# A change to a kernel

A Trainium2 kernel in raw Bass. Each change is traced through the code before it is run; then its result is given, and at the end why.

## The inputs

From the reference program:

~~~python
D_MODEL = 1024
BATCH = 1
SEQ = 256
DEPTH = 2
N_A_LAYERS = (DEPTH + 1) // 2
N_B_LAYERS = DEPTH - N_A_LAYERS
HEAD_DIM = 64
MEM_HEADS = 4
MEM_WIDTH = MEM_HEADS * HEAD_DIM
PRIMARY_WIDTH = D_MODEL - MEM_WIDTH
B_HEADS = PRIMARY_WIDTH // HEAD_DIM
CONV_CH = PRIMARY_WIDTH
CONV_WIDTH = 31
D_FF = 256 * ((8 * D_MODEL // 3 + 255) // 256)
MOBA_BLOCK = 256
MOBA_TOPK = 3
Q_CHUNK = 16
ROPE_THETA = 500000.0
ROPE_DIM = HEAD_DIM // 4
EPS = 1e-6
DEPTH_2 = 1
N_HEADS_A = 4
HEAD_DIM_A = 64
W_A = N_HEADS_A * 2 * HEAD_DIM_A
N_HEADS_B = 4
HEAD_DIM_B = D_MODEL // 8
W_B = N_HEADS_B * HEAD_DIM_B
CONV_W = 4
Q_BLOCK = 128
MLSTM_CHUNK = 64
N_IN = 4 * W_A + 5 * W_B + 2 * N_HEADS_B + 2 * D_MODEL
_drawn_inputs = setup_inputs
def setup_inputs(seed=0):
    out = dict(first_inputs(seed))
    for name, value in second_inputs(seed + 1).items():
        if name != "x":
            out[name + "_2"] = value
    return out
def setup_inputs(seed=0):
    import zlib
    import numpy as np
    out = dict(_drawn_inputs(seed))
    spreads = {}
    factors = {'ffn1_norm_g': 7.608,
     'mix_norm_g': 7.482,
     'mem_norm_g': 8.0,
     'mem_q_norm_g': 8.0,
     'mem_k_norm_g': 8.0,
     'ffn2_norm_g': 8.0,
     'a_ln_g': 48.816,
     'a_ln_b': 41.936,
     'kv_norm_g': 35.354,
     'k_norm_g': 35.449,
     'b_q_norm_g': 40.296,
     'norm_a_2': 197.76,
     'a_dw_bias': 8.0,
     'norm_pre_2': 8.0,
     'norm_post_2': 64.0,
     'b_if_2': 8.0,
     'conv_qk_2': 56.433,
     'lambda_qk_2': 8.0,
     'norm_b_2': 64.0,
     'w_a_2': 2.699,
     'w_b_2': 6.522}
    for name, (base, spread) in spreads.items():
        noise = np.random.default_rng([zlib.crc32(name.encode()), seed]).standard_normal(out[name].shape)
        drawn = base * np.exp(spread * noise) if base else spread * noise
        out[name] = __import__('jax').numpy.asarray(drawn.astype(out[name].dtype))
    for name, factor in factors.items():
        out[name] = (out[name] * factor).astype(out[name].dtype)
    return out
~~~

## The kernel

This version passes the check below. Parts that the changes do not touch are left out, as marked.

~~~python
from contextlib import ExitStack
import concourse.bass as bass
import numpy as np
from concourse import mybir
F32 = mybir.dt.float32
F32R = mybir.dt.float32r
BF16 = mybir.dt.bfloat16
I32 = mybir.dt.int32
ALU = mybir.AluOpType
ACT = mybir.ActivationFunctionType
AX = mybir.AxisListType.X
D = 1024
# ... lines 13 to 19 left out
SLOT = 1024
# ... lines 21 to 26 left out
SLOTS = 403
# ... lines 28 to 73 left out
    def __init__(self, sem, events, by=1):
        self.sem, self.by = sem, by
# ... lines 76 to 78 left out
    def now(self, event):
        assert self.events[self.n] == event, (self.events[self.n], event)
        self.n += 1
        return self.sem, self.by
    def at(self, event):
        return self.sem, self.value[event]
# ... lines 85 to 107 left out
    def ffn(which, l, mid=None):
# ... lines 109 to 159 left out
def buffers(nc, ctx):
    B = Space()
    def sb(name, shape, dt=F32, c=ctx):
        return c.enter_context(nc.sbuf_tensor(name, shape, dt))
    B.psum = ctx.enter_context(nc.psum_tensor("psum", [128, 8, 512], F32))
    B.bank = [B.psum[:, i, :] for i in range(8)]
    B.raw = sb("raw", [128, RAW, SLOT])
    B.whi = sb("whi", [128, SPLIT, SLOT + BESIDE], F32R)
    B.wlo = sb("wlo", [128, SPLIT, SLOT + BESIDE], F32R)
    B.acc = sb("acc", [128, 512])
    B.sqb = sb("sqb", [128, 2, 512])
    B.rowr = sb("rowr", [128, 2, S])
    B.identb = sb("identb", [128, 128], BF16)
# ... lines 173 to 176 left out
    B.maskb = sb("maskb", [128, 128], BF16)
    B.ident4 = sb("ident4", [128, 32])
    B.mhalf = sb("mhalf", [128, 16])
    x1, r1 = activations(1)
    B.x = [x0, x1]
    B.xh, B.xl = ([x[:, :, e, :] for x in (x0, x1)] for e in range(2))
    B.rh, B.rl = ([x[:, :, e, :] for x in (r0, r1)] for e in range(2))
    B.first = sb("first", [128, 80 + 8 * S])
    B.gcol = B.first[:, 0:80].rearrange("p (k g) -> p k g", k=8)
    B.hT = B.first[:, 80:80 + 8 * S].rearrange("p (k n) -> p k n", k=8)
    B.ident = sb("ident", [128, 128])
    B.ones = sb("ones", [128, 128])
    B.upper = sb("upper", [128, 128])
    B.alib = sb("alib", [128, 2, 4, S], BF16)
    B.hg = sb("hg", [128, 6, 64])
    B.small = sb("small", [128, 320])
    B.kTm = [sb(f"kTm{i}", [128, 2, S]) for i in range(2)]
    B.mkv2 = sb("mkv2", [128, 2, 2, 512])
    B.mkv = [B.mkv2[:, 0], B.mkv2[:, 1]]
    B.htmp = sb("htmp", [128, 2, 512])
    B.kblocks = [v.rearrange("p (a k t j) -> p a k t j", a=4, k=2, t=2) for v in (flat(B.kTm[1][:]), B.htmp[:, 0])]
# ... lines 198 to 209 left out
    B.mem = sb("memt", [128, 8, S], F32, mm)
    B.memr = B.mkv2[:].rearrange("p l t n -> p l (t n)")
    F0 = ffn_space(0)
    A = B.a = Space()
    mm.close()
    mx = ExitStack()
    A.taps = sb("taps", [128, 6, 35], F32, mx)
    A.tap4 = sb("tap4", [128, 4, 6, 8], F32, mx)
    A.w4 = sb("w4", [128, 5, 1024], F32, mx)
    A.hc = sb("hc", [128, 6, 32 + S], F32, mx)
    A.h4 = sb("h4", [128, 4, 4, 28 + S], F32, mx)
    A.cv = sb("cv", [128, 6, S], F32, mx)
    A.ln1 = sb("ln1", [128, 128], F32, mx)
    A.diag = sb("diag", [128, 2, 128], F32, mx)
    A.sg = sb("sgm", [128, 2, 512], F32, mx)
    A.gr = sb("grm", [128, 2, 512], F32, mx)
    A.qm = B.sqb[:, 0, :].rearrange("p (t n) -> p t n", t=2)
    A.sq = B.sqb[:, 1, :].rearrange("p (t n) -> p t n", t=2)
    A.qTm = B.acc[:].rearrange("p (k n) -> p k n", k=2)
    A.pbuf = [flat(B.htmp[:]), flat(A.sg[:])]
    A.ptbuf = [flat(A.gr[:]), flat(B.htmp[:])]
    mx.close()
    F1 = ffn_space(1)
    M = B.b = Space()
    kv = ExitStack()
    M.kT = sb("kT", [128, 6, S], F32, kv)
    M.vn = sb("vn", [128, 2, 768], F32, kv)
    M.cs = sb("cs", [128, 2, 2, 8], F32, kv)
    M.posi = sb("posi", [128, 2, 1], I32, kv)
    M.posf = sb("posf", [128, 2], F32, kv)
    M.freq = sb("freq", [128, 8], F32, kv)
    M.ang = sb("ang", [128, 2, 2, 8], F32, kv)
    M.rd = sb("rd", [128, 2, 2, 8], F32, kv)
    sb("even", [128, 20], F32, kv)
    F2 = ffn_space(2)
    mx = ExitStack()
    M.kn = sb("kn", [128, 2, 768], F32, mx)
    M.qn = sb("qn", [128, 2, D], F32, mx)
    M.rtmp = sb("rtmp1", [128, 2, 4, 96], F32, mx)
    M.qT = sb("qT", [128, 8, S], F32, mx)
    M.att = sb("att1", [128, 2, D], F32, mx)
    M.sq = M.att
    M.pbuf = [M.qn[:, 0, :], M.qn[:, 1, :], sb("pb1", [128, D], F32, mx), M.att[:, 0, :]]
    M.rwide = M.rtmp[:].rearrange("p t a b -> p (t a b)").rearrange("p (b n) -> p b n", n=S)
    M.kblocks = flat(M.qT[:])[:, 0:1536].rearrange("p (a k t j) -> p a k t j", a=4, k=6, t=2)
    M.obuf = M.att[:, 1, :].rearrange("p (b n) -> p b n", b=4)
    M.ptbuf = [flat(M.kn[:])[:, 0:D], sb("pt1", [128, D], F32, mx)]
    mx.close()
    kv.close()
    F3 = ffn_space(3)
    B.ffn = [F0, F1, F2, F3]
    T = B.t = Space()
    mx = ExitStack()
    T.va = sb("va", [128, 2, 512], F32, mx)
    T.vb = sb("vb", [128, 2, 512], F32, mx)
    T.zob = sb("zob", [128, 3, 2, 512], F32, mx)
    T.qk = sb("qk", [128, 8, 3 + S], F32, mx)
    T.qkc = sb("qkc", [128, 8, S], F32, mx)
    T.aq = sb("aq", [128, 8, S], F32, mx)
    T.ak = sb("ak", [128, 4, S], F32, mx)
    T.lam = sb("lam", [128, 8], F32, mx)
    T.gt = sb("gt", [128, 2, 8], F32, mx)
    T.gates = sb("gates", [128, 2, 64], F32, mx)
    T.bif = sb("bif", [128, 8], F32, mx)
    T.oa = sb("oa", [128, 2, 512], F32, mx)
    T.ob = sb("ob", [128, 2, 512], F32, mx)
    T.pbuf = sb("pb2", [128, 3, 512], F32, mx)
    T.ptbuf = sb("pt2", [128, 2, 256], F32, mx)
    T.wide = [flat(B.hT[:, 0:4, :]), flat(B.hT[:, 4:8, :]), flat(T.pbuf[:])[:, 0:1024]]
    T.wideT = [flat(T.ptbuf[:]), flat(T.pbuf[:])[:, 1024:1536]]
    T.ctap = T.ptbuf[:, 1, 0:32].rearrange("p (k t) -> p k t", t=4)
    T.lamr = T.ptbuf[:, 0, :].rearrange("p (a d) -> p a d", a=4)
    T.ga = flat(T.qk[:])[:, 0:2048].rearrange("p (a b) -> p a b", b=S)
    T.gb = T.aq
    T.nab = T.va
    T.gw = B.mkv2[:].rearrange("p l t n -> p (l t n)")[:, 0:256].rearrange("p (k n) -> p k n", k=8)
    T.blocks = [t.rearrange("p (q j) -> p q j", j=32)
                for t in (B.htmp[:, 0], B.htmp[:, 1], flat(B.kTm[0][:]), flat(B.kTm[1][:]))]
    T.xrow = [B.mkv2[:, t].rearrange("p t n -> p (t n)") for t in range(2)]
    mx.close()
    return B
def signals(nc, ctx):
    s = Space()
    def sig(name, events, by=1):
        return Signal(ctx.enter_context(nc.semaphore(name)), events, by)
    def steps(name):
        return Steps(ctx.enter_context(nc.semaphore(name)))
    T2 = range(2)
    P4 = range(4)
    ffn_pairs = [(f, p) for f in range(4) for p in range(PAIRS)]
    h_pairs = [(v, p) for v in range(7) for p in P4]
# ... lines 301 to 307 stand in the diff
    s.ld_pos, s.ld_ctap, s.ld_lam = sig("ld_pos", ["all"], 16), sig("ld_ctap", ["all"], 16), sig("ld_lam", ["all"], 16)
    s.ld_bif, s.ld_na, s.ld_nb = sig("ld_bif", ["all"], 16), sig("ld_na", ["all"], 16), sig("ld_nb", ["all"], 16)
    s.ld_gnp = sig("ld_gnp", ["all"], 16)
    s.ld_taps, s.ld_tap4 = sig("ld_taps", ["all"], 16), sig("ld_tap4", ["all"], 16)
    s.k_blocks = sig("mem_k_blocks_turned", T2)
    s.ld_kT = [sig(f"mem_kT{l}_moved", range(16), 16) for l in T2]
    s.kn_blocks = sig("moba_k_blocks_turned", T2)
    s.st_kn, s.ld_kn = sig("moba_k_out", range(8), 16), sig("moba_k_in", P4, 16)
    s.x_blocks = sig("x_blocks_turned", range(4))
    s.ld_rows = sig("x_rows_moved", range(16), 16)
    s.st_hc = sig("st_conv_in", range(3), 16)
    s.ld_h4 = sig("ld_conv_in", [(p, j) for p in range(3) for j in P4], 16)
    s.out_sp = sig("out_sp", range(2), 16)
    s.out_act = sig("out_act", range(2), 16)
    s.w4_first = sig("conv_weights_first", CONV_PE[:1])
    s.consts = sig("consts", ["ones", "ident", "upper", "identb", "mask", "half", "alib", "ident4"])
    s.fills = sig("fills", ["hc", "freq", "qk"])
    s.rstd = sig("rstd", [("n", 0), ("mem", 0), ("mem", 1), ("k0", 0), ("k0", 1), ("n", 1), ("qm", 0),
                          ("qm", 1), "ln", ("n", 2), ("k1", 0), ("k1", 1), ("n", 3), ("n", 4), ("kn", 0), ("kn", 1),
                          ("q", 0), ("q", 1), ("n", 5), ("n", 6), "ya", ("yb", 0), ("yb", 1),
                          ("out", 0)])
    s.pool_step = steps("pool_step")
    s.used = sig("slot_used", range(OUT2 + 4))
    s.pe_norm = sig("pe_norm", [(n, w) for n in range(7) for w in ("stat", "row") if w == "stat" or n in NORM_ROWS])
    s.pe_T = sig("pe_T", [(g, t, 0) for g in ("ya", "yb") for t in T2])
    s.pe_a = sig("pe_mix_a", ["qT", "mean", "var", "row"])
    s.pe_conv = sig("pe_conv", CONV_PE)
    s.pe_b = sig("pe_mix_b", [("qT", t, i) for t in T2 for i in T2])
    s.pe_c = sig("pe_mix_c", ["gt", "F"])
    s.zo0 = sig("zo_first_tile", range(3))
    s.att_s = sig("att_scores", jobs + jobs2)
    s.att_t = sig("att_turned", jobs + jobs2)
    s.att_v = sig("att_values", jobs + jobs2)
    s.tail = sig("out_sums", TAIL)
    s.hi = sig("w_hi", range(SLOTS))
    s.hi0 = sig("first_hi", range(2))
    gens = [("f0", c) for c in range(8)]
    gens += [(g, c) for g in ("mem0", "mem1") for c in range(8)]
    gens += [("m0", c) for c in range(8)]
    gens += [("o0", t, 0) for t in T2] + [("o0", c) for c in LN_ORDER]
    gens += [("f1", c) for c in range(8)]
    gens += [(g, 2 * p + j) for p in P4 for g in ("kv", "f2") for j in T2]
    gens += [("q", c) for c in range(8)]
    gens += [(g, c) for g in ("f3", "w2") for c in range(8)]
    gens += [(g, t, 0) for g in ("ya", "yb") for t in T2]
    gens += [("mg", c) for c in range(4)]
    s.x_hi = sig("x_hi", gens)
    s.x_lo = sig("x_lo", gens)
    s.recip_turned = sig("att_recip_turned", range(8))
    s.recip_wide = sig("att_recip_wide", range(8))
    s.o_hi, s.o_lo = sig("att_hi", range(8)), sig("att_lo", range(8))
    s.row = sig("norm_row", NORM_ROWS)
    s.sq = sig("squares", h_pairs)
    s.silu = sig("ffn_silu", ffn_pairs)
    s.g_hi = sig("ffn_hi", ffn_pairs)
    s.msq = sig("mem_squares", T2)
    s.a_sig = sig("conv_gate", range(3))
    s.cv_act = sig("conv_pe_out", CONV_PE)
    s.qm = sig("qm_rows", T2)
    s.kv = sig("mem_kv_rows", [(l, t) for l in T2 for t in T2])
    s.qT0 = sig("qT_mem", ["all"])
    s.mem_p = sig("mem_p", jobs[0:2])
    s.mem_pd = sig("mem_p_dve", ["half"])
    s.exp = sig("att_exp", jobs + jobs2)
    s.pt_act = sig("att_pT_act", jobs + jobs2)
    s.ln_sq = sig("ln_squares", range(6))
    s.hsq = sig("head_squares", [(k, t) for k in ("k0", "k1") for t in T2] + [("kn", t) for t in T2]
                + [(g, t) for t in T2 for g in ("q0", "q1")])
    s.sin = sig("rotary_sin", ["all"])
    s.rows_act = sig("rows_act", [("kn", 0), ("kn", 1), ("vn", 0), ("vn", 1)])
    s.qTb = sig("qT_moba", [(0, 0), (0, 1), (1, 0)])
    s.qTd = sig("qT_moba_dve", [(1, 1)])
    s.tap0 = sig("conv4_tap0", range(4))
    s.c_act = sig("mix_c_act", ["lam", "ln", ("qk", 0), ("qk", 1)])
    s.v_act = sig("v_rows_act", ["vb", "va"])
    s.ysq = sig("y_squares", [(k, j) for k in ("a", "b") for j in range(8)])
    s.zo_act = sig("zo_act", range(2))
    s.z_fn = sig("zo_fn", [1, 0, 2])
    s.expF = sig("mlstm_floor", P4)
    s.gab_act = sig("gab_sigmoid", range(4))
# ... lines 388 to 391 left out
    s.lo0 = sig("first_lo", ["half"])
# ... lines 393 to 419 left out
    s.rows_dve = sig("rows_dve", [(g, t) for t in T2 for g in ("q1", "q0")] + [("vn", 0), ("vn", 1)])
# ... lines 421 to 427 left out
    s.y = sig("y_rows", [(k, t) for k in ("ya", "yb") for t in T2])
# ... lines 429 to 431 left out
    s.fin = sig("out_rows", [(t, j) for t in T2 for j in T2])
    s.dve_step = steps("dve_step")
    return s
def conv_weights(B, c):
    A = B.a
    return (A.w4[:, CONV_PE.index(c), :].rearrange("p (g m n) -> p g m n", g=4, m=8), wide(A.tap4[:, :, c, :], 3, 32),
            wide(wide(B.ident4[:], 1, 8), 1, 4))
def tensor_engine(nc, B, s):
# ... lines 440 to 450 left out
        for n, (at, b) in enumerate(NORM):
# ... lines 452 to 484 left out
    def first_slots(x, banks):
        for slot in range(4):
            side(slot)
            h, l = weights(slot, 4, 256)
            for i in range(4):
# ... lines 490 to 498 left out
                if slot == 0 and i % 2:
                    pe.wait_ge(*(s.lo.at(0) if i == 3 else s.lo0.at("half")))
# ... lines 501 to 768 left out
    def mem_turn(i):
        pe.wait_ge(*s.mem_p.at(("a", i)))
        if i:
            pe.wait_ge(*s.mem_pd.at("half"))
# ... lines 773 to 1107 left out
def scalar_engine(nc, B, A, s):
# ... lines 1109 to 1113 left out
    def split_to(upto):
        while splits[0] <= min(upto, SLOTS - 1):
            i = splits[0]
            n = plan[i][2], plan[i][4]
            act.wait_ge(*s.w[i % RAW].at(i))
            if i >= SPLIT:
                act.wait_ge(*s.used.at(i - SPLIT))
            act.copy(held(hi_slot(B, i), *n), held(B.raw[:, i % RAW, :], *n)).then_inc(*s.hi.now(i))
            splits[0] += 1
    def use(slot, cap=SLOTS):
        side(slot)
        split_to(min(slot + AHEAD, cap))
    def side(slot):
        for n, (at, b) in enumerate(NORM):
            if slot == at + 2 and n in NORM_ROWS:
                norm_row(n, b)
        if slot == 5:
            first_loads()
        if slot == 12:
            mem_squares()
        if 14 <= slot < 22:
            mem_cols(0, slot - 14)
        if slot == MKV0 + 4:
            mem_rows(0, MKV0 + 3, 4)
        if slot in (34, 36):
            mem_key_squares(0, (slot - 34) // 2, B.sqb)
        if 36 <= slot < 44:
            mem_cols(1, slot - 36)
        if slot in (FFN[1] + 8, FFN[1] + 10):
            mem_key_squares(1, (slot - FFN[1] - 8) // 2, B.htmp)
        if slot == FFN[2]:
            act.wait_ge(*s.used.at(FFN[2] - 1))
            act.dma_start(MB.posi[:], A["positions"][0].rearrange("(t p o) -> p t o", p=128, o=1),
                          allow_slow_non_contiguous=True).then_inc(*s.ld_pos.now("all"))
        if slot == FFN[2] + 12:
            act.wait_ge(*s.ang.at("all"))
            act.activation(MB.cs[:], MB.ang[:], ACT.Sin).then_inc(*s.sin.now("all"))
    def norm_row(n, b):
        act.wait_ge(*s.pe_norm.at((n, "row")))
        act.copy(B.rowr[:, (n + 1) % 2, :], bank[b][:, 128:384]).then_inc(*s.row.now(n))
    def squares(v, p):
        pair = flat(hT[:, 2 * p:2 * p + 2, :])
        if p == 0:
            if v > 0:
                act.wait_ge(*s.h.at((v, 0)))
                act.wait_ge(*s.pe_norm.at((v - 1, "stat")))
            out = B.acc[:]
        elif (v, p) == (0, 3):
            out = B.htmp[:, 0, :]
        else:
            if p == 3:
                act.wait_ge(*s.acc.at((v, 1)))
            elif v > 0:
                act.wait_ge(*s.acc.at((v - 1, 3)))
            out = B.sqb[:, p % 2, :]
        act.activation(out, pair, ACT.Square).then_inc(*s.sq.now((v, p)))
    def prep(v, p, targets):
        if p == 0 and v > 0:
            squares(v, p)
        if v > 0 and p > 0:
            act.wait_ge(*s.h.at((v, p)))
        for gen, gi, x in targets:
            for c in (2 * p, 2 * p + 1):
                act.activation(x[:, c, :], hT[:, c, :], ACT.Copy, scale=gcol[:, c, gi:gi + 1]).then_inc(
                    *s.x_hi.now((gen, c)))
        if p > 0 and v > 0:
            squares(v, p)
    def turned(gen, tt, n, x, d0, banks):
        for i, c in enumerate(range(0, n, 4)):
            m = min(4, n - c)
            act.wait_ge(*s.pe_T.at((gen, tt, i)))
            act.copy(x[:, d0 + c:d0 + c + m, tt * 128:(tt + 1) * 128],
                     bank[banks[i % len(banks)]][:, 0:m * 128].rearrange("p (k n) -> p k n", k=m)).then_inc(
                *s.x_hi.now((gen, tt, i)))
    def start():
        act.wait_ge(*s.consts.at("ones"))
        act.activation(small[0:1, 319:320], B.ones[0:1, 0:1], ACT.Silu)
        def rounded(c):
            act.activation(xh[0][:, c, :], hT[:, c, :], ACT.Copy, scale=gcol[:, c, 0:1]).then_inc(*s.x_hi.now(("f0", c)))
        for i in range(4):
            act.wait_ge(*s.ld_x[i].at("all"))
            rounded(2 * i)
# ... lines 1196 to 1207 stand in the diff
                rounded(2 * i + 1)
                split_to(i)
        for p in range(3):
            squares(0, p)
            split_to(min(p + 3, AHEAD))
    def first_loads():
        for i, g in enumerate((A["mem_q_norm_g"][0], A["mem_k_norm_g"][0], A["mem_k_norm_g"][1], A["k_norm_g"],
                               A["b_q_norm_g"][0], A["mem_q_norm_g"][1])):
            act.dma_start(B.hg[:, i, :], rows128(g)).then_inc(*s.ld_hg.now(i))
        act.dma_start(B.memr, A["mem"][0].rearrange("(t p) d -> p t d", p=128)).then_inc(*s.ld_memr.now("all"))
        act.dma_start(B.mem[:], A["mem_cols"]).then_inc(*s.ld_mem.now("all"))
    def mem_squares():
        act.wait_ge(*s.ld_memr.at("all"))
        for tt in range(2):
            act.activation(B.memr[:, tt, :], B.memr[:, tt, :], ACT.Square,
                           accum_out=small[:, 312 + 2 * tt:313 + 2 * tt]).then_inc(*s.msq.now(tt))
    def mem_cols(l, c):
        if c == 0 and l == 0:
            act.wait_ge(*s.ld_mem.at("all"))
        elif c == 0:
            act.wait_ge(*s.used.at(MKV0 + 3))
        act.activation(rh[1][:, c, :], B.mem[:, c, :], ACT.Copy, scale=gcol[:, c, 8 + l:9 + l]).then_inc(
            *s.x_hi.now((f"mem{l}", c)))
    def ffn(f, targets):
        F = B.ffn[f]
        v = (1, 3, 4, 6)[f]
        def gate_fn(p):
            r = F.gr[:, p % 2, :]
            act.wait_ge(*s.gate.at((f, p)))
            act.activation(r, r, ACT.Silu).then_inc(*s.silu.now((f, p)))
        def up_rounded(p):
            act.wait_ge(*s.mul.at((f, p)))
            act.copy(F.gh[:, 2 * p:2 * p + 2, :], in_pairs(F.pr[:, p % 2, :])).then_inc(*s.g_hi.now((f, p)))
        for p in range(PAIRS):
            if f == 0 and p == LATE:
                for i in range(4):
                    use(MKV0 + i)
            for i in range(4):
                if i == 0 and p == 2:
                    if f == 0:
                        gate_fn(0)
                        gate_fn(1)
                    up_rounded(0)
                if i == 1 and p > 1:
                    up_rounded(p - 1)
                if f == 0 and p == 0 and i == 1:
                    squares(0, 3)
                if i == 3 and p == 1 and f:
                    gate_fn(0)
                if i == 3 and p and (f or p > 1):
                    gate_fn(p)
                use(up_slot(f, p) + i)
        for p in range(4):
            for i in range(6):
                if p == 0 and i == 1:
                    up_rounded(PAIRS - 1)
                use(down_slot(f, p) + i)
            prep(v, p, targets)
    def conv_out(c):
        if c == CONV_PE[0]:
            act.wait_ge(*s.ld_taps.at("all"))
        act.wait_ge(*s.pe_conv.at(c))
        act.activation(MA.cv[:, c, :], bank[6 + CONV_PE.index(c) % 2][:, 0:S], ACT.Identity,
                       bias=MA.taps[:, c, 32:33]).then_inc(*s.cv_act.now(c))
    def mix_a():
        def conv_gate(p):
            if p == 2:
                act.wait_ge(*s.hc.at(0))
            act.wait_ge(*s.a_r.at(p))
            act.activation(MA.sg[:, p % 2, :], MA.gr[:, p % 2, :], ACT.Sigmoid).then_inc(*s.a_sig.now(p))
        for p in range(3):
            for i in range(4):
                if i == 0 and p == 1:
                    conv_gate(0)
                if i == 1 and p == 1:
                    query_out()
                if i == 3 and p == 2:
                    query_turned()
                    conv_out(1)
                use(a_slot(p) + i)
# ... lines 1288 to 1489 left out
    def second():
        act.wait_ge(*s.used.at(QK2 - 1))
        act.dma_start(MC.ctap[:], A["short_taps"]).then_inc(*s.ld_ctap.now("all"))
        act.dma_start(MC.ptbuf[:, 0, :], rows128(A["lambda_qk_2"].rearrange("a b d -> (a b d)"))).then_inc(
            *s.ld_lam.now("all"))
        act.dma_start(MC.bif[:], rows128(A["b_if_2"][0])).then_inc(*s.ld_bif.now("all"))
# ... lines 1496 to 1545 left out
        act.dma_start(MC.nab[:, 0, :], rows128(A["norm_a_2"][0])).then_inc(*s.ld_na.now("all"))
        act.dma_start(MC.nab[:, 1, :], rows128(A["norm_b_2"][0])).then_inc(*s.ld_nb.now("all"))
# ... lines 1548 to 1571 left out
        act.dma_start(flat(MC.zob[:, 0]), rows128(A["norm_post_2"][0])).then_inc(*s.ld_gnp.now("all"))
# ... lines 1573 to 1630 left out
def vector_engine(nc, B, s):
# ... lines 1632 to 1636 left out
    def split_to(upto):
        while splits[0] <= min(upto, SLOTS - 1):
# ... lines 1639 to 1641 left out
            if i == GATE2:
                dve.tensor_tensor(MC.gw[:, :, 0:8], held(B.raw[:, i % RAW, :], *n), wide(gcol[:, :, 7], 2, 8),
                                  ALU.mult).then_inc(*s.lo.now(i))
            else:
                dve.tensor_tensor(held(lo_slot(B, i), *n), held(B.raw[:, i % RAW, :], *n),
# ... lines 1647 to 1652 left out
        for n, (at, b) in enumerate(NORM):
# ... lines 1654 to 1749 left out
    def start():
# ... lines 1751 to 1759 left out
        dve.tensor_tensor(l[:, 0:512], B.raw[:, 0, 0:512], h[:, 0:512].bitcast(F32),
                          ALU.subtract).then_inc(*s.lo0.now("half"))
        rest_of(1)
        dve.wait_ge(*s.hi.at(0))
        dve.tensor_tensor(l[:, 512:1024], B.raw[:, 0, 512:1024], h[:, 512:1024].bitcast(F32),
# ... lines 1765 to 1949 left out
        dve.tensor_tensor(part, part, MA.cv[:, 0, :], ALU.add).then_inc(*s.cv_sum.now("all"))
# ... lines 1951 to 1991 left out
    def mem_weights():
        dve.wait_ge(*s.rsum.at(("a", 1)))
        p = MA.pbuf[1][:, 2 * S:4 * S].rearrange("p (q n) -> p q n", q=2)
        dve.tensor_tensor(p, p, wide(small[:, 190:192], 2, S), ALU.mult).then_inc(*s.mem_pd.now("half"))
# ... lines 1996 to 2036 left out
        dve.tensor_scalar(MB.ang[:], MB.ang[:], 3.1415925, -3.1415925, ALU.min, ALU.max).then_inc(*s.ang.now("all"))
# ... lines 2038 to 2453 left out
def gpsimd_engine(nc, B, s):
# ... lines 2455 to 2459 left out
    def constants():
# ... lines 2461 to 2472 left out
        pool.memset(B.mhalf[:], -0.5).then_inc(*s.consts.now("half"))
# ... lines 2474 to 2503 left out
    pool.wait_ge(*s.consts.at("half"))
# ... lines 2505 to 2558 left out
    g2 = (1.0 - LAM_INIT) ** 2
    pool.wait_ge(*s.ysq.at(("a", 7)))
    step(pool.tensor_scalar(small[:, 208:216], small[:, 200:208], 1.0 / (128 * g2), EPS / g2, ALU.mult, ALU.add))
    pool.tensor_tensor(small[:, 208:216], small[:, 208:216], B.mhalf[:, 0:8], ALU.pow).then_inc(*s.rstd.now("ya"))
    for tt in range(2):
        pool.wait_ge(*s.ysq.at(("b", 4 * tt + 3)))
        rstd(("yb", tt), small[:, 216 + 4 * tt:220 + 4 * tt], small[:, 224 + 4 * tt:228 + 4 * tt], 128, 4)
    for tt in range(2):
        ss, r = small[:, 240 + 4 * tt:242 + 4 * tt], small[:, 242 + 4 * tt:243 + 4 * tt]
        pool.wait_ge(*s.fsq.at((tt, 0)))
        step(pool.tensor_scalar(r, ss[:, 0:1], 1.0, EPS, ALU.mult, ALU.add))
        pool.wait_ge(*s.fsq.at((tt, 1)))
        t = pool.tensor_tensor(r, ss[:, 1:2], r, ALU.add)
        if tt == 0:
            step(t)
            pool.tensor_tensor(r, r, B.mhalf[:, 0:1], ALU.pow).then_inc(*s.rstd.now(("out", 0)))
        else:
            t.then_inc(*s.out_rest.now("last"))
def sync_engine(nc, B, A, s):
    sp = nc.sync
    MA = B.a
    def conv_loads():
        sp.wait_ge(*s.x_lo.at(("mem1", 7)))
        sp.dma_start(MA.taps[:], A["conv_taps"]).then_inc(*s.ld_taps.now("all"))
        sp.dma_start(MA.tap4[:], A["conv_taps_by_four"]).then_inc(*s.ld_tap4.now("all"))
    def conv_copies(p):
        n = 28 + S
        sp.wait_ge(*s.hc.at(p))
        sp.dma_start(B.conv_mem[p].rearrange("b c n -> c b n"), MA.hc[:, 2 * p:2 * p + 2, :]).then_inc(*s.st_hc.now(p))
        sp.wait_ge(*s.st_hc.at(p))
        if p == 2:
            sp.wait_ge(*s.pe_conv.at(1))
        src = B.conv_mem[p].rearrange("b (g c) n -> c (b g) n", c=32)
        for q in range(4):
            blocks = MA.h4[32 * q:32 * q + 32, (3, 0, 2)[p]:(4, 2, 4)[p]].rearrange("p b g n -> p (b g) n")
            sp.dma_start(blocks, src[:, 0 if p else 4:8, q:q + n]).then_inc(*s.ld_h4.now((p, q)))
    def input_cols(i):
        ends = (0, 80 + 2 * S, 80 + 4 * S, 80 + 6 * S, 80 + 8 * S)
        q = slice(ends[i], ends[i + 1])
        sp.dma_start(B.first[:, q], A["gains_and_x"][:, q]).then_inc(*s.ld_x[i].now("all"))
    def rows_move(q):
        a, b = q // 4, q % 4
        if q == 0:
            sp.wait_ge(*s.x_blocks.at(3))
        rows = B.mkv2[32 * b:32 * b + 32].rearrange("p t a n -> p (t a n)").rearrange("p (q f) -> p q f", f=128)
        sp.dma_start(rows[:, :, 32 * a:32 * a + 32], B.t.blocks[b][32 * a:32 * a + 32]).then_inc(*s.ld_rows.now(q))
    def mem_keys_move(l, q):
        a, b = q // 4, q % 4
        if q == 0:
            sp.wait_ge(*s.k_blocks.at(l))
            if l == 1:
                sp.wait_ge(*s.ld_kT[0].at(15))
        keys = B.kTm[l][32 * a:32 * a + 32].rearrange("p k (t n) -> p (k t) n", t=2)
        sp.dma_start(keys[:, :, 32 * b:32 * b + 32],
                     B.kblocks[l][32 * b:32 * b + 32, a].rearrange("p k t j -> p (k t) j")).then_inc(*s.ld_kT[l].now(q))
    def keys_out(tt):
        sp.wait_ge(*s.kn_blocks.at(tt))
        for b in range(4):
            sp.dma_start(B.key_mem[:, tt::2, b], B.b.kblocks[32 * b:32 * b + 32, :, :, tt, :].rearrange(
                "p a k j -> p (a k) j")).then_inc(*s.st_kn.now(4 * tt + b))
    input_cols(0)
    for j, (_, _, nk, _, n) in enumerate(weight_plan()):
        if j in (1, 2, 3):
            input_cols(j)
        if j == 56:
            conv_loads()
        if j in (89, 92, 95):
            conv_copies((89, 92, 95).index(j))
        for l, j0 in ((0, 57), (1, FFN[1] + 27)):
            if j0 <= j < j0 + 16:
                mem_keys_move(l, j - j0)
        if j in (QLIN + 12, QLIN + 13):
            keys_out(j - QLIN - 12)
        if j == QLIN + 15:
            sp.wait_ge(*s.st_kn.at(7))
            for a in range(4):
                sp.dma_start(flat(B.b.kT[:])[32 * a:32 * a + 32], B.key_mem[:, 12 * a:12 * a + 12].rearrange(
                    "i r b j -> i (r b j)")).then_inc(*s.ld_kn.now(a))
        if ZO2 + 10 <= j < ZO2 + 26:
            rows_move(j - ZO2 - 10)
# ... lines 2639 to 2647 stand in the diff
        sp.wait_ge(*s.fin.at((tt, 1)))
        sp.dma_start(B.out[0, tt * 128:(tt + 1) * 128, 512:1024],
                     flat(B.t.qkc[:])[:, tt * 1024 + 512:(tt + 1) * 1024]).then_inc(*s.out_sp.now(tt))
    sp.wait_ge(*s.out_act.at(1))
    sp.wait_ge(*s.out_sp.at(1))
def program(nc, A, out):
    with ExitStack() as ctx:
        B = buffers(nc, ctx)
        B.out = out
        B.conv_mem = nc.dram_tensor("conv_mem", (3, 2, 128, 32 + S), F32, kind="Internal").ap()
        B.key_mem = nc.dram_tensor("key_mem", (32, 48, 4, 32), F32, kind="Internal").ap()
        s = signals(nc, ctx)
        tensor_engine(nc, B, s)
        scalar_engine(nc, B, A, s)
        vector_engine(nc, B, s)
        gpsimd_engine(nc, B, s)
        sync_engine(nc, B, A, s)
_INS = ['mem', 'positions', 'mem_q_norm_g', 'mem_k_norm_g', 'k_norm_g', 'b_q_norm_g', 'norm_post_2', 'b_if_2',
        'lambda_qk_2', 'norm_a_2', 'norm_b_2']
def in_cols(rows):
    a = np.asarray(rows)
    return a.reshape(a.shape[0], -1, 128).transpose(2, 1, 0)
def laid_out(inputs):
    def get(name):
        return np.asarray(inputs[name])
    gains = [get("ffn1_norm_g")[0], get("mix_norm_g")[0], get("ffn2_norm_g")[0], get("kv_norm_g"), get("ffn1_norm_g")[1],
             get("mix_norm_g")[1], get("ffn2_norm_g")[1], get("norm_pre_2")[0], get("mem_norm_g")[0], get("mem_norm_g")[1]]
    kernel31 = get("a_dw_kernel")[0, :, 0, :]
    none = np.zeros_like(kernel31[:1])
    taps = in_cols(np.concatenate([kernel31, none, get("a_dw_bias"), get("a_ln_g"), get("a_ln_b")]))
    by_four = taps[:, :, 0:32].reshape(4, 32, 6, 8, 4).transpose(4, 1, 0, 2, 3).reshape(128, 4, 6, 8)
    slots = np.zeros((SLOTS, 128, SLOT), np.float32)
    for i, (source, k0, nk, c0, n) in enumerate(weight_plan()):
        parts = source if isinstance(source[0], tuple) else (source,)
        to = slots[i, :, 0:nk * max(n, 128)].reshape(128, len(parts), nk // len(parts), max(n, 128))[:, :, :, 0:n]
        for e, (name, l) in enumerate(parts):
            w, m = get(name) if l is None else get(name)[l], nk // len(parts)
            to[:, e] = w[k0 * 128:(k0 + m) * 128, c0:c0 + n].reshape(m, 128, n).transpose(1, 0, 2)
    return {"slots": slots, "mem_cols": in_cols(get("mem")[0]),
            "gains_and_x": np.concatenate([in_cols(v).reshape(128, -1) for v in (np.stack(gains), get("x")[0])], 1),
            "conv_taps": taps, "conv_taps_by_four": by_four, "short_taps": in_cols(get("conv_qk_2")[0])}
def kernel(**inputs):
    import numpy as _np
    import concourse.bacc as _bacc
    from concourse import mybir as _mybir
    from concourse.bass_utils import run_bass_kernel_spmd as _run
    nc = _bacc.Bacc("TRN2", target_bir_lowering=False, num_devices=1)
    arrays, args = {}, {}
    given = {name: inputs[name] for name in _INS}
    given.update(laid_out(inputs))
    for name, value in given.items():
        a = _np.ascontiguousarray(value)
        arrays[f"in_{name}"] = a
        args[name] = nc.dram_tensor(f"in_{name}", a.shape, _mybir.dt.from_np(a.dtype), kind="ExternalInput").ap()
    out = nc.dram_tensor("out_0", (1, S, D), _mybir.dt.float32, kind="ExternalOutput").ap()
    program(nc, args, out)
    r = _run(nc, [arrays], core_ids=[0])
    return r.results[0]["out_0"]
~~~

## The check

Each version is built for the chip and then run in the instruction-level simulator with its race detector on. The run must end, and the outputs must be finite and agree with the reference within bounds. A version can fail by a data race, a semaphore race, a deadlock, NaN or inf, wrong values, a read of memory that it has not written, or a refusal by the build. The simulator fills memory that was never written with NaN and refuses most reads of bytes that still belong to an earlier tile.

## Change 1, to the kernel above

~~~diff
--- before.py
+++ after.py
@@ -301,7 +301,7 @@
     jobs = [("a", i) for i in range(2)] + [("b", i) for i in range(8)]
     jobs2 = [(k, g) for k in ("d", "m") for g in P4]
     s.w = [sig(f"w_in{i}", range(i, SLOTS, RAW), 16) for i in range(RAW)]
-    s.w_half = sig("w_first_half", ["all"], 16)
+    s.w_half = [sig(f"w_first_half{i}", ["half"], 16) for i in T2]
     s.ld_x = [sig(f"ld_x{i}", ["all"], 16) for i in range(4)]
     s.ld_hg = sig("ld_head_gains", range(6), 16)
     s.ld_mem, s.ld_memr = sig("ld_mem", ["all"], 16), sig("ld_mem_rows", ["all"], 16)
@@ -1196,12 +1196,12 @@
             if i < 2:
                 if i:
                     rounded(3)
-                act.wait_ge(*(s.w[1].at(1) if i else s.w_half.at("all")))
+                act.wait_ge(*s.w_half[i].at("half"))
                 h, r = hi_slot(B, i), B.raw[:, i, :]
                 act.copy(h[:, 0:512], r[:, 0:512]).then_inc(*s.hi0.now(i))
                 if i == 0:
                     rounded(1)
-                    act.wait_ge(*s.w[0].at(0))
+                act.wait_ge(*s.w[i].at(i))
                 act.copy(h[:, 512:1024], r[:, 512:1024]).then_inc(*s.hi.now(i))
                 splits[0] += 1
             else:
@@ -2639,9 +2639,9 @@
         if j >= RAW:
             sp.wait_ge(*s.lo.at(j - RAW))
         m = nk * max(n, 128)
-        if j == 0:
-            sp.dma_start(B.raw[:, 0, 0:512], A["slots"][0, :, 0:512]).then_inc(*s.w_half.now("all"))
-            sp.dma_start(B.raw[:, 0, 512:1024], A["slots"][0, :, 512:1024]).then_inc(*s.w[0].now(0))
+        if j < 2:
+            sp.dma_start(B.raw[:, j, 0:512], A["slots"][j, :, 0:512]).then_inc(*s.w_half[j].now("half"))
+            sp.dma_start(B.raw[:, j, 512:1024], A["slots"][j, :, 512:1024]).then_inc(*s.w[j].now(j))
             continue
         sp.dma_start(B.raw[:, j % RAW, 0:m], A["slots"][j, :, 0:m]).then_inc(*s.w[j % RAW].now(j))
     for tt in range(2):
~~~

### Trace

1. Hunks.
- signals: `s.w_half`, one semaphore with event `"all"`, becomes a list of two, `w_first_half0` and `w_first_half1`, event `"half"`, by 16.
- scalar `start()`: for i = 0 and 1 the first copy waits on `s.w_half[i]`; the wait on `s.w[i].at(i)` moves out of `if i == 0`, before the second copy. It touches `B.raw[:, 1]`, `hi_slot(B, 1)`, `hi0` and `hi`.
- sync: slots 0 and 1 are both loaded as columns 0:512 and 512:1024, on `w_half[j]` and `w[j]`.

2. Signal values. `T2 = range(2)` is defined above the list in `signals`. `s.w[1]` has events `range(1, SLOTS, RAW)`, so its first event is 1. For j = 1 the sync engine calls `w_half[1].now("half")` once and `w[1].now(1)` once. The next `now` on `w[1]` is for 1 + RAW, as before. Each semaphore rises by 16 per DMA, so the assertion in `now` holds and `at(1)` is still 16.

3. Can two DMAs fill one count? The Trainium skill's DMA page warns that two DMAs in flight on one semaphore can meet a wait early. Here the halves of slot 1 use different semaphores, and 16 is the full increment of each. The later load on `w[1]`, j = 1 + RAW, sits behind `sp.wait_ge(*s.lo.at(j - RAW))`, that is `lo.at(1)`. The low part of slot 1 needs the high part, which ACT writes after waiting for `w[1]`. No early fill arises.

4. Coverage of the slot. Formerly slot 1 moved `m = nk * max(n, 128)` columns. `first_slots` takes `weights(slot, 4, 256)` for slots 0 to 3, giving m = 4*256 = 1024. The two halves cover 0:512 and 512:1024 exactly. `continue` skips only the single load; `input_cols(1)` and the other j-tests stand above it. The DRAM source rows are SLOT = 1024 wide, so both slices are in bounds.

5. ACT by hand.
- i = 0: `ld_x[0]`, rounded(0), wait `w_half[0]` >= 16, copy 0:512, `hi0` event 0; rounded(1); wait `w[0]` >= 16, copy 512:1024, `hi` event 0. Same as before.
- i = 1: `ld_x[1]`, rounded(2), rounded(3), wait `w_half[1]` >= 16, copy `r[:, 0:512]`, `hi0` event 1; wait `w[1]` >= 16, copy 512:1024, `hi` event 1; `splits[0]` = 2.
- i = 2 takes the else branch, `split_to(2)`, from slot 2, with `w[2]` untouched if RAW > 2; the AHEAD and RAW arithmetic is not altered.
The order of `x_hi` events ("f0", 0..3) is unchanged.

6. Does `w[1]` alone now let somebody read an unlanded first half? The increment that `w[1].at(1)` waits for is now that of the load of columns 512:1024; DMAs on one queue need not complete in order. ACT has both waits before the `hi` increment, so a follower of `hi.at(1)` is behind both halves. The DVE start lines after slot 0 are left out, so its wait for slot 1 is not printed. Its subtraction, though, must read h as well as raw, and h's second half exists only after `hi` event 1.

7. What does `hi0` event 1 newly mean? Formerly it also implied that the whole raw slot had landed. Now it implies the first half only. A follower at `hi0` can legitimately use h 0:512, written from raw 0:512, whose load `w_half[1]` covers. Anything reading the second half for the residual needs h 512:1024 and hence `hi.at(1)`. The PE's printed low-part wait for slot 0, `s.lo0.at("half")`, does not touch slot 1, and PE takes split weights rather than raw.

8. Deadlock? The sync engine issues x part 0, slot 0 halves, x part 1, slot 1 halves, then x part 2, with no waits while j < RAW. ACT's new wait depends on a DMA issued unconditionally, earlier than anything ACT must free. No cycle appears.

9. Build legality. The halves are [128, 512] fp32 DMAs on an HWDGE queue, the form slot 0 already had, 128 runs of 2 KiB. No buffer grows. One semaphore is added against the 256 on the core, of which some are reserved; the printed signals, mostly single semaphores, look under that, although the full list and RAW are not shown. No printed line still uses `s.w_half.at("all")`.

10. Reuse of raw slot 1. The load at j = 1 + RAW waits for `lo.at(1)`, which follows the ACT copies and both halves' landing. The write after write on columns 0:512 is ordered through `w_half[1]`, ACT, `hi` and `lo`.

11. Weighing. No fault is found. The riskiest new access is the read of raw slot 1 columns 0:512 while its other half is in flight; `act.wait_ge(*s.w_half[i].at("half"))` closes it, and `act.wait_ge(*s.w[i].at(i))` closes the second half. The remainder is the unprinted DVE start. The forecast is that the version passes.

Verdict before the run: it passes the check (chance of passing: 94 in 100).

### Result

The version passed the check. It also gave the right result on a Trainium2 chip.

## Why change 1 passed

A near version failed with a semaphore race:

~~~text
SemaphoreRace: Activation (I-10741) waits for semaphore $107 w_first_half >= 16, which can be met by SP (I-15243) (incremented it to 16) and also by SP (I-15246) (incremented it to 32): on hardware the wait may pass after either.
~~~

From that version to this one:

~~~diff
--- before.py
+++ after.py
@@ -302,5 +302,5 @@
     jobs2 = [(k, g) for k in ("d", "m") for g in P4]
     s.w = [sig(f"w_in{i}", range(i, SLOTS, RAW), 16) for i in range(RAW)]
-    s.w_half = sig("w_first_half", T2, 16)
+    s.w_half = [sig(f"w_first_half{i}", ["half"], 16) for i in T2]
     s.ld_x = [sig(f"ld_x{i}", ["all"], 16) for i in range(4)]
     s.ld_hg = sig("ld_head_gains", range(6), 16)
@@ -1197,5 +1197,5 @@
                 if i:
                     rounded(3)
-                act.wait_ge(*s.w_half.at(i))
+                act.wait_ge(*s.w_half[i].at("half"))
                 h, r = hi_slot(B, i), B.raw[:, i, :]
                 act.copy(h[:, 0:512], r[:, 0:512]).then_inc(*s.hi0.now(i))
@@ -2641,5 +2641,5 @@
         m = nk * max(n, 128)
         if j < 2:
-            sp.dma_start(B.raw[:, j, 0:512], A["slots"][j, :, 0:512]).then_inc(*s.w_half.now(j))
+            sp.dma_start(B.raw[:, j, 0:512], A["slots"][j, :, 0:512]).then_inc(*s.w_half[j].now("half"))
             sp.dma_start(B.raw[:, j, 512:1024], A["slots"][j, :, 512:1024]).then_inc(*s.w[j].now(j))
             continue
~~~

Slots 0 and 1 now both arrive as two DMAs, so two first-half loads are in flight together. `sp` issues both without waiting for ACT. The easiest break is ACT's first copy for each slot, which must follow that slot's own load.

The line `s.w_half = [sig(f"w_first_half{i}", ["half"], 16) for i in T2]` keeps it right. Each semaphore has one DMA, so 16 on `w_first_half0` can only mean slot 0's first half, and `act.wait_ge(*s.w_half[i].at("half"))` picks the matching one. The second halves use `s.w[j]`, already separate, and `act.wait_ge(*s.w[i].at(i))` precedes the copy of 512:1024.

The near version had `sig("w_first_half", T2, 16)`. Its message says that ACT's wait for 16 (I-10741) can be met by I-15243 or I-15246 on SP. These are the first-half loads of slots 0 and 1, the only DMAs that raise `w_first_half` there. The deciding rule stands in the message and in the Trainium skill's DMA page: two DMAs in flight on one semaphore can fill each other's count, so each in-flight slot needs its own unless the waiter needs their full sum. On a chip, slot 0 could then be copied before it had fully landed (not run).

The trace in hindsight. The forecast was right. Step 3 asked the deciding question, whether two DMAs can fill one count, but answered it only within one slot: "the halves of slot 1 use different semaphores". Step 2 supplies the other half: `w_half[1]` gets a single `now("half")`. Step 3 never compares slot 0's first half with slot 1's, the pair in the near message, though the list in step 1 separates them. Steps 6 and 7 rested on left-out DVE and PE lines, and step 9 on an incomplete semaphore list. The clean build and run settle those doubts for the simulator and the build; the chip run gave the right result too.

To carry over. When a load is split so that a second DMA comes into flight beside one already signalled, check that no two of the in-flight DMAs raise the same semaphore unless the waiter needs their full sum.
